# A change to a kernel

A Trainium2 kernel in Tile. Each change is traced through the code before it is run; then its result is given, and at the end why.

## The inputs

From the reference program:

~~~python
D_MODEL = 1024
BATCH = 1
SEQ = 256
DEPTH = 4
N_MIXERS = 3
N_A_LAYERS = (DEPTH + 2) // 3
N_B_LAYERS = (DEPTH + 1) // 3
N_C_LAYERS = DEPTH // 3
RMS_EPS = 1e-6
CONV_W = 3
NA_HEAD_DIM = 64
NA_HEADS = D_MODEL // NA_HEAD_DIM
GRID_W = 64
NA_MAX_ROWS = 8
NA_COLS = 16
NA_QCOLS = 16
NA_SPAN = NA_QCOLS + NA_COLS
HYENA_ORDER = 2
HYENA_BANDS = 16
HYENA_EMB = 1 + 2 * HYENA_BANDS
HYENA_FILTER_HIDDEN = 64
HYENA_DECAY_TARGET = 1e-2
HYENA_FAST_DECAY = 0.3
HYENA_SLOW_DECAY = 1.5
FFN_HIDDEN = ((8 * D_MODEL + 3 * 256 - 1) // (3 * 256)) * 256
DEPTH_2 = 1
N_META = 16
CHUNK = 128
META_PAD = (-N_META) % CHUNK
RET_HEADS = 8
RET_DK = 64
RET_DV = 128
RET_QK_W = RET_HEADS * RET_DK
RET_V_W = RET_HEADS * RET_DV
MLA_HEADS = 8
MLA_Q_RANK = 384
MLA_KV_RANK = 256
MLA_NOPE = 64
MLA_ROPE = 32
MLA_DV = 64
MLA_QK = MLA_NOPE + MLA_ROPE
D_FF = ((-(-8 * D_MODEL // 3) + 255) // 256) * 256
ROPE_BASE = 10000.0
GN_EPS = 1e-5
D_IN = int(sum(SPLIT_SIZES))
def setup_inputs(seed=0):
    out = dict(first_inputs(seed))
    for name, value in second_inputs(seed + 1).items():
        if name != "x":
            out[name + "_2"] = value
    return out
def setup_inputs(seed=0):
    import zlib
    import numpy as np
    out = dict(_drawn_inputs(seed))
    spreads = {}
    factors = {'b_q_norm_g': 8.0,
     'b_k_norm_g': 8.0,
     'b_rpb': 8.0,
     'c_short_b': 7.004,
     'c_f_b1': 8.0,
     'c_f_b2': 8.0,
     'c_f_freq': 8.0,
     'norm_mix_w_2': 8.0,
     'ret_gn_w_2': 8.0,
     'mla_q_norm_w_2': 8.0,
     'mla_kv_norm_w_2': 8.0,
     'norm_ffn_w_2': 7.53}
    for name, (base, spread) in spreads.items():
        noise = np.random.default_rng([zlib.crc32(name.encode()), seed]).standard_normal(out[name].shape)
        drawn = base * np.exp(spread * noise) if base else spread * noise
        out[name] = __import__('jax').numpy.asarray(drawn.astype(out[name].dtype))
    for name, factor in factors.items():
        out[name] = (out[name] * factor).astype(out[name].dtype)
    return out
~~~

## The kernel

This version passes the check below. Parts that the changes do not touch are left out, as marked.

~~~python
import math
from contextlib import ExitStack
import numpy as np
import concourse.bass as bass
import concourse.tile as tile
from concourse import mybir
F32 = mybir.dt.float32
F32R = mybir.dt.float32r
AF = mybir.ActivationFunctionType
ALU = mybir.AluOpType
AX = mybir.AxisListType
PSUM = bass.MemoryType.PSUM
P = 128
T = 256
M = 16
TM = T + M
D = 1024
KD = D // P
# ... lines 19 to 25 left out
def stream_plan(parts):
    plan = []
    def add(name, mat, layer, cols, nk):
        plan.append((name, mat, layer, np.asarray(cols), nk))
    def ffn(i):
        for j in range(KF):
            add(f"g{i}_{j}", "f_w13", i, j * P + R(P), KD)
            add(f"u{i}_{j}", "f_w13", i, FF + j * P + R(P), KD)
        for m in range(KD):
            add(f"d{i}_{m}", "f_w2", i, m * P + R(P), KF)
    def outp(name, mat, layer, nk=KD):
        for m in range(KD):
            add(f"{name}_{m}", mat, layer, m * P + R(P), nk)
    def mixer_a(i, ia):
        for j in range(KD):
            for s, nm in ((1, "c"), (2, "u"), (0, "b")):
                add(f"a{i}{nm}_{j}", "a_w_in", ia, s * D + j * P + R(P), KD)
        outp(f"ao{i}", "a_w_out", ia)
    def mixer_b():
        for half in range(2):
            add(f"bv_{half}", "b_w_qkv", 0, 2 * D + half * 512 + R(512), KD)
            for j in range(half * 4, half * 4 + 4):
                add(f"bq_{j}", "b_w_qkv", 0, j * P + R(P), KD)
# ... lines 49 to 56 stand in the diff
        o = np.cumsum([0, 512, 512, 1024, 1024, 384, 256, 32, 1024, 1024])
        rq, rk, rv, rg, cq, ckv, kr, gr, gm = [int(v) for v in o[:9]]
        w = "w_in_2"
        for j in range(2):
            add(f"ckv_{j}", w, 0, ckv + j * P + R(P), KD)
        for j in range(3):
            add(f"cq_{j}", w, 0, cq + j * P + R(P), KD)
        sw = np.concatenate([R(16) + 16, R(16)])
        add("kr", w, 0, kr + np.concatenate([sw, sw, R(32), R(32)]), KD)
        add("rk_0", w, 0, rk + R(P), KD)
        add("rq_0", w, 0, rq + R(P), KD)
        add("uv", "w_uv_2", 0, R(512), 2)
        for j in range(4):
            if j:
                add(f"rk_{j}", w, 0, rk + j * P + R(P), KD)
                add(f"rq_{j}", w, 0, rq + j * P + R(P), KD)
            add(f"uk_{j}", "w_uk_2", 0, j * P + R(P), 2)
            for h in (2 * j, 2 * j + 1):
                b = 96 * h
                add(f"uq_{h}", "w_uq_2", 0,
                    np.concatenate([b + R(64), b + 64 + R(32), b + 64 + sw]), 3)
                add(f"rv_{h}", w, 0, rv + h * P + R(P), KD)
                add(f"rg_{h}", w, 0, rg + h * P + R(P), KD)
                add(f"gr_{h}", w, 0, gr + h * P + R(P), KD)
                add(f"gm_{h}", w, 0, gm + h * P + R(P), KD)
        for m in range(KD):
            add(f"ro_{m}", "w_ret_out_2", 0, m * P + R(P), KD)
            add(f"mo_{m}", "w_mla_out_2", 0, m * P + R(P), 4)
        outp("wo", "w_o_2", 0)
        for j in range(KF):
            add(f"g4_{j}", "w_ffn_gate_2", 0, j * P + R(P), KD)
            add(f"u4_{j}", "w_ffn_up_2", 0, j * P + R(P), KD)
        for m in range(KD):
            add(f"d4_{m}", "w_ffn_down_2", 0, m * P + R(P), KF)
    for p in parts:
        if p.startswith("f"):
            ffn(int(p[1:]))
        elif p.startswith("a"):
            mixer_a(int(p[1]), int(p[2]))
        elif p == "b":
            mixer_b()
        elif p == "c":
            mixer_c()
        elif p == "s":
            second()
    return plan
PARTS = ("a00", "f0", "b", "f1", "c", "f2", "a31", "f3", "s")
def pack_stream(plan, inp):
    out = []
    for _, mat, layer, cols, nk in plan:
        w = inp[mat]
# ... lines 108 to 113 left out
        out.append(w.reshape(nk, P, len(cols)).transpose(1, 0, 2).reshape(P, -1))
# ... lines 115 to 121 left out
for _name, _w in (("nm", 32), ("nf", 32), ("nm2", 8), ("nf2", 8), ("nfin", 8), ("aconv", 48),
                  ("cw", 72), ("cb", 24), ("skip", 16), ("gnw", 8), ("qn", 3), ("kvn", 2),
# ... lines 124 to 127 left out
def pack_vecs(inp):
# ... lines 129 to 133 left out
    put("nm", feat(inp["norm_mix_g"]))
    put("nf", feat(inp["norm_ffn_g"]))
    put("nm2", feat(inp["norm_mix_w_2"]))
    put("nf2", feat(inp["norm_ffn_w_2"]))
    put("nfin", feat(inp["norm_final_w_2"]))
    put("aconv", feat(inp["a_conv_w"]))
    put("cw", feat(inp["c_short_w"]))
    put("cb", feat(inp["c_short_b"]))
    put("skip", feat(inp["c_f_skip"]))
    put("gnw", feat(inp["ret_gn_w_2"]))
    put("qn", feat(inp["mla_q_norm_w_2"]))
    put("kvn", feat(inp["mla_kv_norm_w_2"]))
    put("bq", np.tile(inp["b_q_norm_g"].reshape(64, 1), (2, 1)))
    put("bk", np.tile(inp["b_k_norm_g"].reshape(64, 1), (2, 1)))
    put("df", np.tile(inp["ret_decay_fwd_2"].reshape(1, 8), (P, 1)))
    put("db", np.tile(inp["ret_decay_bwd_2"].reshape(1, 8), (P, 1)))
    put("b1", inp["c_f_b1"].reshape(64, 1))
    put("b2", inp["c_f_b2"].reshape(64, 1))
    put("fr", inp["c_f_freq"].reshape(64, 1))
    return v
CST = {"ident": 0, "ones": 128, "blk": 256, "center": 384, "perm": 512,
# ... lines 155 to 177 left out
def tables():
    t = np.zeros((P, NTAB), np.float64)
    p = np.arange(P)
    def ang(pos, dim):
        half = dim // 2
        inv = (np.float32(10000.0) ** (-np.arange(half, dtype=np.float32) / np.float32(half)))
# ... lines 184 to 207 left out
def hyena_consts():
# ... lines 209 to 216 left out
    dec = np.exp((-t * deltas).astype(np.float64))
    dec = dec.reshape(P, 2, D)
# ... lines 219 to 236 left out
class Body:
# ... lines 238 to 286 left out
    def aux(self, shape=None):
        t = self.px.tile([P, 512], F32, tag="aux", name="aux")
        return t
    def proj(self, name, xh, xl, n=T):
        acc = self.acc(n)
        nk = self.plan[self.ei][4]
        mm = self.nc.tensor.matmul
        for k, wh, wl in self.weights(name):
            mm(acc, wh, xh[k][:, :n], start=k == 0, stop=False)
            mm(acc, wh, xl[k][:, :n], start=False, stop=False)
            mm(acc, wl, xh[k][:, :n], start=False, stop=k == nk - 1)
        return acc
    def vec(self, name, i=0, n=1, p0=0, p1=P):
        o = VEC[name] + i
        return self.vecs[p0:p1, o:o + n]
    def cst(self, name, n=P):
        o = CST[name]
        src = self.dft if name[0] in "cis" and name not in ("center", "ident") else self.cs
        return src[:, o:o + n]
# ... lines 306 to 308 left out
    def tmp(self, tag, shape=(P, TM), dt=F32, bufs=None):
        kw = {"bufs": bufs} if bufs else {}
        return self.tp.tile(list(shape), dt, tag=tag, name=tag, **kw)
    def ntmp(self, tag):
        return self.np.tile([P, TM], F32, tag=tag, name=tag)
    def setup(self):
# ... lines 315 to 319 left out
        for k in range(KD):
            self.x.append(self.cp.tile([P, TM], F32, tag=f"x{k}", name=f"x{k}"))
# ... lines 322 to 325 left out
        self.xh = [self.cp.tile([P, TM], F32R, tag=f"xh{k}", name=f"xh{k}") for k in range(KD)]
        self.xl = [self.cp.tile([P, TM], F32R, tag=f"xl{k}", name=f"xl{k}") for k in range(KD)]
# ... lines 328 to 330 left out
    def splitop(self, src, hi, lo, g=None, eng=None):
        nc = self.nc
        if g is None:
            nc.scalar.copy(hi, src)
            nc.vector.tensor_tensor(lo, src, hi.bitcast(F32), ALU.subtract)
        else:
            nc.scalar.activation(hi, src, AF.Copy, scale=g)
            nc.vector.scalar_tensor_tensor(lo, src, g, hi.bitcast(F32), ALU.mult, ALU.subtract)
# ... lines 339 to 341 left out
    def feed_norm(self, k):
# ... lines 343 to 350 left out
        if q["split"]:
            self.splitop(src, v(self.xh[k]), v(self.xl[k]), self.vec(q["g"], q["gi"] * KD + k))
        s = self.ntmp("sq")
        nc.scalar.activation(v(s), src, AF.Square)
        if self.sq is None:
# ... lines 356 to 360 left out
    def rsqrt(self, src, out, scale, eps, n, p1=P, preload=False):
# ... lines 362 to 365 left out
        nc.scalar.activation(t, src, AF.Identity, scale=scale, bias=self.eps[:p1, eps:eps + 1])
# ... lines 367 to 369 left out
        nc.scalar.activation(y, b, AF.Exp, scale=-0.5)
# ... lines 371 to 373 left out
        nc.scalar.activation(out, b, AF.Copy, scale=-0.5)
    def end_norm(self):
        n = self.nrm["n"]
        ss = self.aux()
        self.nc.tensor.matmul(ss[:, :n], self.cst("ones"), self.sq[:, :n], start=True, stop=True)
        rb = self.ntmp("rb")
        self.rsqrt(ss[:, :n], rb[:, :n], 1.0 / D, 0, n, preload=True)
        self.rb = rb
        return rb
    def residual(self, name, ops, nxt, perm=False):
        nc = self.nc
        oh, ol = ops
        if nxt:
            self.begin_norm(*nxt)
        for m in range(KD):
            acc = self.proj(f"{name}_{m}", oh, ol)
            x = self.x[m][:, :T]
            if perm:
                x = x.rearrange("p (r c) -> p r c", r=4)
                acc = acc.rearrange("p (c r) -> p r c", r=4)
            nc.vector.tensor_tensor(x, x, acc, ALU.add)
            if nxt:
                self.feed_norm(m)
        if nxt:
            self.end_norm()
    def op_tiles(self, n, width=T):
# ... lines 400 to 406 stand in the diff
        for j in range(KF):
            ag = self.proj(f"g{i}_{j}", self.xh, self.xl)
            au = self.proj(f"u{i}_{j}", self.xh, self.xl)
            g = self.tmp("f_g")[:, :T]
            u = self.tmp("f_u")[:, :T]
            nc.vector.tensor_tensor(g, ag, rb, ALU.mult)
            nc.scalar.activation(g, g, AF.Silu)
# ... lines 414 to 419 stand in the diff
        if b is None:
            nc.scalar.activation(out, src[:, 1:T + 1], AF.Copy, scale=w[1])
        else:
            nc.scalar.activation(out, src[:, 1:T + 1], AF.Identity, scale=w[1], bias=b)
        nc.vector.scalar_tensor_tensor(out, src[:, 0:T], w[0], out, ALU.mult, ALU.add)
        nc.vector.scalar_tensor_tensor(out, src[:, 2:T + 2], w[2], out, ALU.mult, ALU.add)
    def padded(self, tag):
        t = self.tmp(tag, (P, T + 2))
        self.nc.gpsimd.memset(t[:, 0:1], 0.0)
        self.nc.gpsimd.memset(t[:, T + 1:T + 2], 0.0)
        return t
    def mixer_a(self, i, ia, nxt):
        nc = self.nc
        oh, ol = self.op_tiles(KD)
        rb = self.rb[:, :T]
        rb2 = self.tmp("rb2")[:, :T]
        nc.gpsimd.tensor_tensor(rb2, rb, rb, ALU.mult)
        for j in range(KD):
            ac = self.proj(f"a{i}c_{j}", self.xh, self.xl)
            au = self.proj(f"a{i}u_{j}", self.xh, self.xl)
            ab = self.proj(f"a{i}b_{j}", self.xh, self.xl)
            cu = self.padded("a_cu")
            c = self.tmp("a_c")[:, :T]
            y = self.tmp("a_y")[:, :T]
            nc.vector.tensor_tensor(c, ac, rb2, ALU.mult)
            nc.vector.tensor_tensor(cu[:, 1:T + 1], c, au, ALU.mult)
            self.conv3(y, cu, [self.vec("aconv", (ia * 3 + s) * KD + j) for s in range(3)])
            b = self.tmp("a_b")[:, :T]
            nc.vector.tensor_tensor(b, ab, rb, ALU.mult)
            nc.vector.tensor_tensor(y, y, b, ALU.mult)
            self.splitop(y, oh[j], ol[j])
        self.residual(f"ao{i}", (oh, ol), nxt)
    def mixer_b(self, nxt):
        nc, mm = self.nc, self.nc.tensor.matmul
        oh, ol = self.op_tiles(KD)
        rb = self.rb[:, :T]
        rt = self.tmp("b_rt", (P, 2))
        for t in range(2):
            ps = self.aux()
            nc.tensor.transpose(ps[:, :P], rb[:, t * P:(t + 1) * P], self.cst("ident"))
            nc.scalar.copy(rt[:, t:t + 1], ps[:, 0:1])
        v = self.bpool.tile([P, 2, D], F32, tag="b_v", name="b_v", bufs=1)
        self.prest = [self.bpool.tile([P, 512], F32, tag=f"b_pr{i}", name=f"b_pr{i}", bufs=1) for i in range(2)]
        for t in self.prest:
            nc.gpsimd.memset(t, 0.0)
        qk, pp = {}, {}
        for j in range(KD + 2):
            if j < KD:
                if j % 4 == 0:
                    self.values(j // 4, v, rt)
                qk[j] = self.pair_qk(j, rb)
            if 0 <= j - 1 < KD:
                pp[j - 1] = self.pair_softmax(j - 1, *qk.pop(j - 1))
            if j - 2 >= 0:
                self.pair_out(j - 2, pp.pop(j - 2), v, oh[j - 2], ol[j - 2])
        self.residual("bo", (oh, ol), nxt, perm=True)
    def values(self, half, v, rt):
        nc, mm = self.nc, self.nc.tensor.matmul
        av = [self.pa.tile([P, 512], F32, tag="acc", name="acc") for _ in range(2)]
        for k, wh, wl in self.weights(f"bv_{half}", 512):
            for t in range(2):
                s = slice(t * P, (t + 1) * P)
                mm(av[t], self.xh[k][:, s], wh, start=k == 0, stop=False)
                mm(av[t], self.xh[k][:, s], wl, start=False, stop=False)
                mm(av[t], self.xl[k][:, s], wh, start=False, stop=k == KD - 1)
        for t in range(2):
            nc.scalar.activation(v[:, t, half * 512:(half + 1) * 512], av[t], AF.Copy, scale=rt[:, t:t + 1])
    def pair_qk(self, j, rb):
        nc, mm = self.nc, self.nc.tensor.matmul
        s = self.tmp("b_s", (P, 512))
        for i, nm in enumerate(("q", "k")):
            a = self.proj(f"b{nm}_{j}", self.xh, self.xl)
            nc.vector.tensor_tensor(s[:, i * T:(i + 1) * T], a, rb, ALU.mult)
        y = self.tmp("b_y", (P, 512))
        nc.scalar.activation(y, s, AF.Square)
        ss = self.aux()
        mm(ss, self.cst("blk"), y, start=True, stop=True)
# ... lines 497 to 501 left out
        nc.scalar.activation(y, z, AF.Exp, scale=-0.5)
# ... lines 503 to 506 left out
        for i, nm in enumerate(("q", "k")):
            c = slice(i * T, (i + 1) * T)
            o = self.tmp("b_" + nm, (P, T), bufs=3)
            nc.vector.scalar_tensor_tensor(o, s[:, c], self.vec("b" + nm), z[:, c], ALU.mult, ALU.mult)
            out.append(o)
        return out
    def pair_softmax(self, j, q, k):
        nc, mm = self.nc, self.nc.tensor.matmul
        pp = []
        for hh in range(2):
            h0 = hh * 64
            bias = self.bpool.tile([P, 320], F32, tag="b_bias", name="b_bias", bufs=3)
            nc.sync.dma_start(bias, self.a["bias"][2 * j + hh])
            ps = self.aux()
            for t in range(2):
                mm(ps[:, t * 160:(t + 1) * 160], q[h0:h0 + 64, t * P:(t + 1) * P],
                   k[h0:h0 + 64, t * 96:t * 96 + 160], start=True, stop=True)
            sc = self.bpool.tile([P, 2, 160], F32, tag="b_sc", name="b_sc", bufs=4)
            nc.vector.scalar_tensor_tensor(sc.rearrange("p t n -> p (t n)"), ps[:, :320], 0.125 / 4, bias,
                                           ALU.mult, ALU.add)
            st = self.bpool.tile([P, 8], F32, tag="b_st", name="b_st", bufs=4)
# ... lines 528 to 531 left out
            nc.vector.reciprocal(st[:, 4:6], st[:, 2:4])
            for t in range(2):
                nc.vector.tensor_scalar(sc[:, t, :], sc[:, t, :], st[:, 4 + t:5 + t], None, ALU.mult)
            pp.append(sc)
        return pp
    def pair_out(self, j, pp, v, oh, ol):
        nc, mm = self.nc, self.nc.tensor.matmul
        big = self.aux()
        small = self.aux()
        for t in range(2):
            for hh in range(2):
                o = (t * 2 + hh) * P
                nc.tensor.transpose(big[:, o:o + P], pp[hh][:, t, 32 * t:32 * t + P], self.cst("ident"))
                r0 = 0 if t else P
                nc.tensor.transpose(small[:32, o:o + P], pp[hh][:, t, r0:r0 + 32], self.cst("ident"))
        pm = self.bpool.tile([P, 512], F32, tag="b_pm", name="b_pm", bufs=2)
# ... lines 548 to 551 left out
        po = self.aux()
        for t in range(2):
            for hh in range(2):
                o = (t * 2 + hh) * P
                c0 = (2 * j + hh) * 64
                out = po[hh * 64:hh * 64 + 64, t * P:(t + 1) * P]
                mm(out, v[:, t, c0:c0 + 64], pm[:, o:o + P], start=True, stop=False)
                mm(out, v[:, 1 - t, c0:c0 + 64], pr[:, o:o + P], start=False, stop=True)
        self.splitop(po[:, :T], oh, ol)
    def sin(self, out, arg, n):
        nc = self.nc
        k = self.fp.tile([64, n], F32, tag="s_k", name="s_k")
        big = 12582912.0
        nc.vector.tensor_scalar(k, arg, float(1.0 / (2 * math.pi)), big, ALU.mult, ALU.add)
        nc.vector.tensor_scalar(k, k, big, None, ALU.subtract)
        c1 = 6.28125
        c2 = float(np.float32(0.0019340515136718750))
        c3 = float(2 * math.pi - c1 - c2)
        for c in (c1, c2, c3):
            nc.vector.scalar_tensor_tensor(arg, k, -c, arg, ALU.mult, ALU.add)
        pi = 3.1415925
        nc.vector.tensor_scalar(arg, arg, -pi, pi, ALU.max, ALU.min)
        nc.scalar.activation(out, arg, AF.Sin)
    def hyena_filters(self, hp, fp):
# ... lines 576 to 588 stand in the diff
            ps = self.aux()
            mm(ps[:64, :T], w, zt if hid is None else hid, start=True, stop=True)
            arg = fp.tile([64, T], F32, tag="h_arg", name="h_arg", bufs=2)
# ... lines 592 to 633 stand in the diff
                    mm(po[:, s * CB:(s + 1) * CB], self.cst(co), sd[1][:, s, :], start=True, stop=True)
# ... lines 635 to 710 stand in the diff
        cs, sq = [], None
        for i, nm in enumerate(names):
            a = self.proj(nm, self.xh, self.xl, n)
            c = sp.tile([P, TM], F32, tag="s_c", name="s_c", bufs=5)
            nc.vector.tensor_tensor(c[:, :n], a, self.rb[:, :n], ALU.mult)
            s = self.ntmp("sq")
            nc.scalar.activation(s[:, :n], c[:, :n], AF.Square)
            if sq is not None:
                t = self.ntmp("sqs")
                nc.gpsimd.tensor_tensor(t[:, :n], sq[:, :n], s[:, :n], ALU.add)
                s = t
            sq = s
            cs.append(c)
        ss = self.aux()
        nc.tensor.matmul(ss[:, :n], self.cst("ones"), sq[:, :n], start=True, stop=True)
# ... lines 726 to 728 left out
        for i, c in enumerate(cs):
            nc.vector.scalar_tensor_tensor(c[:, :n], c[:, :n], self.vec(gname, i), r[:, :n], ALU.mult, ALU.mult)
            h = sp.tile([P, TM], F32R, tag=f"{tag}h{i}", name=f"{tag}h{i}", bufs=1)
            l = sp.tile([P, TM], F32R, tag=f"{tag}l{i}", name=f"{tag}l{i}", bufs=1)
            self.splitop(c[:, :n], h[:, :n], l[:, :n])
            hi.append(h)
            lo.append(l)
        return hi, lo
    def rope_pair(self, sp, which, j, n):
        nc, mm = self.nc, self.nc.tensor.matmul
        a = self.proj(f"r{which}_{j}", self.xh, self.xl, n)
        s = self.tmp("r_s")[:, :n]
        nc.vector.tensor_tensor(s, a, self.rb[:, :n], ALU.mult)
        ps = self.aux()
        mm(ps[:, :n], self.cst("perm"), s, start=True, stop=True)
        o = sp.tile([P, TM], F32, tag=f"r_{which}", name=f"r_{which}", bufs=2)[:, :n]
        u = self.tmp("r_u")[:, :n]
        nc.vector.tensor_tensor(u, ps[:, :n], self.tab(which + "sin", n), ALU.mult)
# ... lines 747 to 749 left out
    def gate(self, name, out, silu):
        nc = self.nc
        a = self.proj(name, self.xh, self.xl)
        s = self.tmp("g_s")[:, :T]
        nc.vector.tensor_tensor(s, a, self.rb[:, :T], ALU.mult)
        nc.scalar.activation(out, s, AF.Tanh, scale=0.5)
        if silu is None:
# ... lines 757 to 760 left out
    def second(self, tp, nxt):
        nc = self.nc
        rh, rl = self.op_tiles(KD)
        gr = [tp.tile([P, T], F32, tag=f"gr{k}", name=f"gr{k}", bufs=1) for k in range(KD)]
        gm = [tp.tile([P, T], F32, tag=f"gm{k}", name=f"gm{k}", bufs=1) for k in range(KD)]
        mh = [tp.tile([P, T], F32R, tag=f"mh{k}", name=f"mh{k}", bufs=1) for k in range(4)]
        ml = [tp.tile([P, T], F32R, tag=f"ml{k}", name=f"ml{k}", bufs=1) for k in range(4)]
        with self.tc.tile_pool(name="sp", bufs=1) as sp:
            self.tp = sp
            self.heads(sp, rh, rl, gr, gm, mh, ml)
        with self.tc.tile_pool(name="mp", bufs=1) as mp:
            self.tp = mp
            mgh, mgl = self.op_tiles(KD)
            for m in range(KD):
                ar = self.proj(f"ro_{m}", rh, rl)
                am = self.proj(f"mo_{m}", mh, ml)
                nc.vector.tensor_tensor(gr[m], gr[m], ar, ALU.mult)
                nc.vector.tensor_tensor(gm[m], gm[m], am, ALU.mult)
                nc.vector.tensor_tensor(gr[m], gr[m], gm[m], ALU.add)
                self.splitop(gr[m], mgh[m], mgl[m])
            self.residual("wo", (mgh, mgl), nxt)
    def heads(self, sp, rh, rl, gr, gm, mh, ml):
        nc, mm = self.nc, self.nc.tensor.matmul
        rb = self.rb
# ... lines 785 to 787 left out
        nc.scalar.activation(lg, self.vec("df", 0, 16), AF.Exp)
# ... lines 789 to 791 left out
        a = self.proj("kr", self.xh, self.xl, TM)
        s = self.tmp("r_s")
        nc.vector.tensor_tensor(s, a, rb[:, :TM], ALU.mult)
# ... lines 795 to 803 left out
        for t in range(3):
            a = self.pa.tile([P, 512], F32, tag="acc", name="acc")
            s = slice(t * P, (t + 1) * P) if t < 2 else slice(144, 272)
# ... lines 807 to 814 left out
        po = None
        for h in range(8):
            j = h // 2
            if h % 2 == 0:
# ... lines 819 to 821 left out
                po = self.aux()
# ... lines 823 to 827 left out
            a = self.proj(f"uq_{h}", cqh, cql)
            q = sp.tile([P, T], F32, tag="qe", name="qe", bufs=2)
            nc.vector.tensor_tensor(q, a, self.tab("ctab", T), ALU.mult)
            self.mla_head(sp, h, q, kt[h % 2], v, po)
            if h % 2:
                self.splitop(po[:, :T], mh[j], ml[j])
# ... lines 834 to 836 left out
    def mla_head(self, sp, h, q, k, v, po):
        nc, mm = self.nc, self.nc.tensor.matmul
        sc_ = float(96.0 ** -0.5)
        pr = []
        for t in range(2):
            ps = self.aux()
            mm(ps[:, :TM], q[:, t * P:(t + 1) * P], k, start=True, stop=True)
            st = sp.tile([P, 4], F32, tag="m_st", name="m_st", bufs=4)
            p = sp.tile([P, TM], F32, tag="m_p", name="m_p", bufs=3)
            nc.vector.tensor_reduce(st[:, 0:1], ps[:, :TM], AX.X, ALU.max, negate=True)
            nc.vector.tensor_scalar(st[:, 1:2], st[:, 0:1], sc_, None, ALU.mult)
            nc.scalar.activation(p, ps[:, :TM], AF.Exp, bias=st[:, 1:2], scale=sc_, accum_out=st[:, 2:3])
            nc.vector.reciprocal(st[:, 3:4], st[:, 2:3])
            nc.vector.tensor_scalar(p, p, st[:, 3:4], None, ALU.mult)
            pr.append(p)
        big, small = self.aux(), self.aux()
        for kt in range(2):
            for t in range(2):
                o = (kt * 2 + t) * P
                nc.tensor.transpose(big[:, o:o + P], pr[t][:, kt * P:(kt + 1) * P], self.cst("ident"))
        for t in range(2):
            nc.tensor.transpose(small[:32, t * P:(t + 1) * P], pr[t][:, TM - 32:TM], self.cst("ident"))
# ... lines 859 to 863 left out
        out = po[(h % 2) * 64:(h % 2) * 64 + 64, :T]
        c = slice(h * 64, h * 64 + 64)
# ... lines 866 to 868 left out
    def ret_head(self, sp, h, rk, rq, lg, rh, rl):
        nc, mm = self.nc, self.nc.tensor.matmul
        g = sp.tile([P, 400], F32, tag="r_g", name="r_g", bufs=2)
        nc.scalar.activation(g, self.tab("p1", 400), AF.Copy, scale=lg[:, h:h + 1])
        nc.vector.scalar_tensor_tensor(g, self.tab("p2", 400), lg[:, 8 + h:9 + h], g, ALU.mult, ALU.add)
        nc.scalar.activation(g, g, AF.Exp)
        a = self.proj(f"rv_{h}", self.xh, self.xl, TM)
        vf = self.tmp("r_vf")
        nc.vector.tensor_tensor(vf, a, self.rb[:, :TM], ALU.mult)
        ps = self.aux()
        for t in range(2):
            mm(ps[:, t * P:(t + 1) * P], vf[:, t * P:(t + 1) * P], self.cst("center"), start=True, stop=True)
        mm(ps[:16, 256:384], vf[:, T:TM], self.cst("center"), start=True, stop=True)
        v = sp.tile([P, 384], F32, tag="r_v", name="r_v", bufs=2)
        nc.scalar.copy(v[:, :256], ps[:, :256])
        nc.scalar.copy(v[:16, 256:], ps[:16, 256:384])
        r0 = (h % 2) * 64
        s, sm = self.aux(), self.aux()
# ... lines 887 to 890 left out
        sd = sp.tile([P, 3, T], F32, tag="r_sd", name="r_sd", bufs=2)
        for t in range(2):
            nc.vector.tensor_tensor(sd[:, t, :], s[:, t * T:(t + 1) * T], g[:, (1 - t) * P:(1 - t) * P + T], ALU.mult)
        nc.vector.tensor_tensor(sd[:16, 2, :], sm[:16, :T], g[:16, 144:400], ALU.mult)
        po = self.aux()
        mm(po[:, :T], v[:, 0:128], sd[:, 0, :], start=True, stop=False)
        mm(po[:, :T], v[:, 128:256], sd[:, 1, :], start=False, stop=False)
        mm(po[:, :T], v[:16, 256:384], sd[:16, 2, :], start=False, stop=True)
        o2 = self.tmp("r_o2")[:, :T]
        y = self.tmp("r_y")[:, :T]
        nc.scalar.activation(o2, po[:, :T], AF.Square)
        nc.scalar.copy(y, po[:, :T])
        ss = self.aux()
        mm(ss[:, :T], self.cst("ones"), o2, start=True, stop=True)
# ... lines 905 to 908 left out
        self.gate(f"rg_{h}", ga, self.vec("gnw", h))
        nc.vector.tensor_tensor(y, y, ga, ALU.mult)
        self.splitop(y, rh, rl)
    def final(self):
        nc = self.nc
        for k in range(KD):
            o = self.tmp("fin")[:, :T]
            nc.vector.scalar_tensor_tensor(o, self.x[k][:, :T], self.vec("nfin", k), self.rb[:, :T],
# ... lines 917 to 921 left out
    def norm_of(self, part):
        if part[0] == "f":
            i = int(part[1:])
            return ("nf2", 0) if i == 4 else ("nf", i)
        if part[0] == "a":
            return ("nm", int(part[1]))
        if part == "b":
            return ("nm", 1, T, True)
        if part == "c":
# ... lines 931 to 936 stand in the diff
        order = []
        for p in self.parts:
            order.append(p)
            if p == "s":
                order.append("f4")
        self.begin_norm(*self.norm_of(order[0]))
# ... lines 943 to 967 stand in the diff
                self.final()
            else:
                self.dump()
def make_arrays(inp, parts=PARTS):
    plan = stream_plan(parts)
    zt, dec = hyena_consts()
    cs, dft = consts()
    arrays = {
        "w": pack_stream(plan, inp),
        "xt": np.ascontiguousarray(inp["x"][0].T),
        "mt": np.ascontiguousarray(inp["meta_tokens_2"].T),
        "vecs": pack_vecs(inp),
        "cs": cs,
        "dft": dft,
        "tab": tables(),
        "zt": zt,
        "dec": dec,
        "fw1": np.ascontiguousarray(inp["c_f_w1"][0]),
        "fw2": np.ascontiguousarray(inp["c_f_w2"][0]),
        "fw3": np.ascontiguousarray(inp["c_f_w3"][0].reshape(64, 2, 2, D)),
        "bias": pack_bias(inp["b_rpb"]),
# ... lines 989 to 993 left out
def kernel(**inputs):
    import concourse.bacc as bacc
    from concourse.bass_utils import run_bass_kernel_spmd
    inp = {k: np.asarray(v) for k, v in inputs.items()}
    plan, arrays = make_arrays(inp)
# ... lines 999 to 1001 left out
    aps["out"] = nc.dram_tensor("out", (D, T), F32, kind="ExternalOutput").ap()
# ... lines 1003 to 1006 left out
~~~

## The check

Each version is built for the chip and then run in the instruction-level simulator with its race detector on. The run must end, and the outputs must be finite and agree with the reference within bounds. A version can fail by a data race, a semaphore race, a deadlock, NaN or inf, wrong values, a read of memory that it has not written, or a refusal by the build. The simulator fills memory that was never written with NaN and refuses most reads of bytes that still belong to an earlier tile. Tile gives a tile its slot at its first write; tiles of one tag take their slots in the order in which the code first writes them, while other ready work may be reordered; a deadlock over slots is found when the kernel is built.

## Change 1, to the kernel above

~~~diff
--- before.py
+++ after.py
@@ -49,8 +49,8 @@
                 add(f"bk_{j}", "b_w_qkv", 0, D + j * P + R(P), KD)
         outp("bo", "b_w_out", 0)
     def mixer_c():
-        for j in range(KD):
-            for s, nm in ((0, "v"), (1, "x1"), (2, "x2")):
+        for s, nm in ((0, "v"), (1, "x1"), (2, "x2")):
+            for j in range(KD):
                 add(f"c{nm}_{j}", "c_w_in", 0, s * D + j * P + R(P), KD)
         outp("co", "c_w_out", 0)
     def second():
@@ -400,7 +400,7 @@
         oh = [self.tp.tile([P, width], F32R, tag=f"oh{k}", name=f"oh{k}", bufs=1) for k in range(n)]
         ol = [self.tp.tile([P, width], F32R, tag=f"ol{k}", name=f"ol{k}", bufs=1) for k in range(n)]
         return oh, ol
-    def ffn(self, i, nxt):
+    def ffn(self, i, nxt, side=None):
         nc = self.nc
         oh, ol = self.op_tiles(KF)
         rb = self.rb[:, :T]
@@ -414,6 +414,11 @@
             nc.vector.tensor_tensor(u, au, rb, ALU.mult)
             nc.vector.tensor_tensor(u, u, g, ALU.mult)
             self.splitop(u, oh[j], ol[j])
+            if side is not None and j % 2 == 0:
+                next(side, None)
+        if side is not None:
+            for _ in side:
+                pass
         self.residual(f"d{i}", (oh, ol), nxt)
     def conv3(self, out, src, w, b=None):
         nc = self.nc
@@ -576,13 +581,13 @@
         nc, mm, a = self.nc, self.nc.tensor.matmul, self.a
         self.fp = fp
         self.dft = hp.tile([P, NDFT], F32, tag="dft", name="dft")
-        nc.sync.dma_start(self.dft, a["dft"])
-        zt = fp.tile([33, T], F32, tag="h_z", name="h_z", bufs=1)
-        w1 = fp.tile([33, 64], F32, tag="h_w1", name="h_w1", bufs=1)
-        w2 = fp.tile([64, 64], F32, tag="h_w2", name="h_w2", bufs=1)
+        zt = fp.tile([33, T], F32, tag="h_z", name="h_z")
+        w1 = fp.tile([33, 64], F32, tag="h_w1", name="h_w1")
+        w2 = fp.tile([64, 64], F32, tag="h_w2", name="h_w2")
         nc.sync.dma_start(zt, a["zt"])
         nc.sync.dma_start(w1, a["fw1"])
         nc.sync.dma_start(w2, a["fw2"])
+        nc.sync.dma_start(self.dft, a["dft"])
         fr = self.vec("fr", p1=64)
         hid = None
         for w, b in ((w1, "b1"), (w2, "b2")):
@@ -592,42 +597,35 @@
             nc.vector.tensor_scalar(arg, ps[:64, :T], self.vec(b, p1=64), fr, ALU.add, ALU.mult)
             hid = fp.tile([64, T], F32, tag="h_hid", name="h_hid", bufs=2)
             self.sin(hid, arg, T)
-        self.H = {}
+        yield
         CB = 256
+        self.H = [hp.tile([P, 2, 2, D], F32, tag=f"hs{n}", name=f"hs{n}") for n in range(2)]
+        self.hinv = hp.tile([P, 2, KD], F32, tag="hinv", name="hinv")
         for n in range(2):
-            hs = hp.tile([P, 2, D], F32, tag=f"hs{n}", name=f"hs{n}", bufs=1)
-            hd = hp.tile([P, 2, D], F32, tag=f"hd{n}", name=f"hd{n}", bufs=1)
-            self.H[n] = (hs, hd)
             for cb in range(D // CB):
                 c = slice(cb * CB, (cb + 1) * CB)
-                w3 = fp.tile([64, 2, CB], F32, tag="h_w3", name="h_w3")
-                dec = fp.tile([P, 2, CB], F32, tag="h_dec", name="h_dec")
+                w3 = fp.tile([64, 2, CB], F32, tag="h_w3", name="h_w3", bufs=2)
+                dec = fp.tile([P, 2, CB], F32, tag="h_dec", name="h_dec", bufs=2)
                 nc.sync.dma_start(w3, a["fw3"][:, n, :, c])
                 nc.sync.dma_start(dec, a["dec"][:, :, c])
                 wsd = fp.tile([64, 2, CB], F32, tag="h_wsd", name="h_wsd")
-                nc.vector.tensor_tensor(wsd[:, 0, :], w3[:, 0, :], w3[:, 1, :], ALU.add)
-                nc.vector.tensor_tensor(wsd[:, 1, :], w3[:, 0, :], w3[:, 1, :], ALU.subtract)
-                sd = []
+                nc.gpsimd.tensor_tensor(wsd[:, 0, :], w3[:, 0, :], w3[:, 1, :], ALU.add)
+                nc.gpsimd.tensor_tensor(wsd[:, 1, :], w3[:, 0, :], w3[:, 1, :], ALU.subtract)
+                sd, mx = [], []
                 for par in range(2):
                     ps = self.aux()
                     mm(ps, hid[:, par::2], wsd.rearrange("p s c -> p (s c)"), start=True, stop=True)
                     f = fp.tile([P, 2, CB], F32, tag=f"h_f{par}", name=f"h_f{par}")
-                    for s in range(2):
-                        nc.vector.tensor_tensor(f[:, s, :], ps[:, s * CB:(s + 1) * CB], dec[:, par, :], ALU.mult)
+                    nc.vector.tensor_tensor(f, ps.rearrange("p (s c) -> p s c", s=2),
+                                            dec[:, par:par + 1, :].to_broadcast([P, 2, CB]), ALU.mult)
                     if par == 0:
                         nc.gpsimd.memset(f[0:1, 1, :], 0.0)
                     sd.append(f)
-                mx = []
-                for par in range(2):
                     ab = fp.tile([P, 2, CB], F32, tag="h_ab", name="h_ab", bufs=2)
-                    nc.scalar.activation(ab, sd[par], AF.Abs)
-                    nc.vector.tensor_tensor(ab[:, 0, :], ab[:, 0, :], ab[:, 1, :], ALU.max)
+                    nc.scalar.activation(ab, f, AF.Abs)
+                    nc.gpsimd.tensor_tensor(ab[:, 0, :], ab[:, 0, :], ab[:, 1, :], ALU.max)
                     mx.append(ab)
-                nc.vector.tensor_tensor(mx[0][:, 0, :], mx[0][:, 0, :], mx[1][:, 0, :], ALU.add)
-                ps = self.aux()
-                mm(ps[:, :CB], self.cst("ones"), mx[0][:, 0, :], start=True, stop=True)
-                inv = fp.tile([P, CB], F32, tag="h_inv", name="h_inv")
-                nc.vector.reciprocal(inv, ps[:, :CB])
+                nc.gpsimd.tensor_tensor(mx[0][:, 0, :], mx[0][:, 0, :], mx[1][:, 0, :], ALU.add)
                 pe, po = self.aux(), self.aux()
                 for s, (ce, co) in enumerate((("cosE", "cosO"), ("sinE", "sinO"))):
                     mm(pe[:, s * CB:(s + 1) * CB], self.cst(ce), sd[0][:, s, :], start=True, stop=True)
@@ -635,76 +633,95 @@
                 odd = fp.tile([P, 2, CB], F32, tag="h_odd", name="h_odd")
                 nc.scalar.copy(odd.rearrange("p s c -> p (s c)"), po)
                 pev = pe.rearrange("p (s c) -> p s c", s=2)
-                nc.vector.tensor_tensor(hs[:, :, c], pev, odd, ALU.add)
-                nc.vector.tensor_tensor(hd[:, :, c], pev, odd, ALU.subtract)
-                for h in (hs, hd):
-                    for s in range(2):
-                        nc.vector.tensor_tensor(h[:, s, c], h[:, s, c], inv, ALU.mult)
-    def long_conv(self, hp, us, n, g, gates, outs):
+                nc.vector.tensor_tensor(self.H[n][:, 0, :, c], pev, odd, ALU.add)
+                nc.vector.tensor_tensor(self.H[n][:, 1, :, c], pev, odd, ALU.subtract)
+                ps = self.aux()
+                for i in range(2):
+                    mm(ps[:, i * P:(i + 1) * P], mx[0][:, 0, i * P:(i + 1) * P], self.cst("ones"),
+                       start=True, stop=True)
+                nc.vector.reciprocal(self.hinv[:, n, 2 * cb:2 * cb + 2],
+                                     ps[:, :256].rearrange("p (i c) -> p i c", i=2)[:, :, 0])
+                yield
+    def conv_front(self, hp, us, n, g):
         nc, mm = self.nc, self.nc.tensor.matmul
         ps = self.aux()
         for i in range(2):
             for par in range(2):
                 o = par * 256 + i * P
                 nc.tensor.transpose(ps[:, o:o + P], us[i][:, par::2], self.cst("ident"))
-        ut = hp.tile([P, 2, 256], F32, tag="l_ut", name="l_ut")
+        ut = hp.tile([P, 2, 256], F32, tag="l_ut", name="l_ut", bufs=2)
         nc.scalar.copy(ut.rearrange("p a c -> p (a c)"), ps)
         pe, po = self.aux(), self.aux()
         for s, (ce, co) in enumerate((("cosE", "cosO"), ("sinE", "sinO"))):
             mm(pe[:, s * 256:(s + 1) * 256], self.cst(ce), ut[:, 0, :], start=True, stop=True)
             mm(po[:, s * 256:(s + 1) * 256], self.cst(co), ut[:, 1, :], start=True, stop=True)
-        odd = hp.tile([P, 512], F32, tag="l_odd", name="l_odd")
+        odd = hp.tile([P, 512], F32, tag="l_odd", name="l_odd", bufs=2)
         nc.scalar.copy(odd, po)
-        xs = hp.tile([P, 2, 2, 256], F32, tag="l_x", name="l_x", bufs=1)
+        xs = hp.tile([P, 2, 2, 256], F32, tag="l_x", name="l_x")
         nc.vector.tensor_tensor(xs[:, 0].rearrange("p s c -> p (s c)"), pe, odd, ALU.add)
         nc.vector.tensor_tensor(xs[:, 1].rearrange("p s c -> p (s c)"), pe, odd, ALU.subtract)
-        c = slice(g * 256, (g + 1) * 256)
-        ys = hp.tile([P, 2, 2, 256], F32, tag="l_y", name="l_y", bufs=1)
-        m = hp.tile([P, 2, 256], F32, tag="l_m", name="l_m")
-        for d in range(2):
-            h = self.H[n][d]
-            nc.vector.tensor_tensor(ys[:, d], xs[:, d], h[:, 0:1, c].to_broadcast([P, 2, 256]), ALU.mult)
-            for s in range(2):
-                nc.vector.tensor_tensor(m[:, s, :], xs[:, d, 1 - s, :], h[:, 1, c], ALU.mult)
-            nc.vector.tensor_tensor(ys[:, d, 0, :], ys[:, d, 0, :], m[:, 0, :], ALU.subtract)
-            nc.vector.tensor_tensor(ys[:, d, 1, :], ys[:, d, 1, :], m[:, 1, :], ALU.add)
-        yc = hp.tile([P, 2, 2, 256], F32, tag="l_yc", name="l_yc", bufs=1)
+        h = self.H[n][:, :, :, g * 256:(g + 1) * 256]
+        ys = hp.tile([P, 2, 2, 256], F32, tag="l_y", name="l_y")
+        m = hp.tile([P, 2, 2, 256], F32, tag="l_m", name="l_m")
+        for s in range(2):
+            nc.vector.tensor_tensor(ys[:, :, s, :], xs[:, :, s, :], h[:, :, 0, :], ALU.mult)
+            nc.gpsimd.tensor_tensor(m[:, :, s, :], xs[:, :, 1 - s, :], h[:, :, 1, :], ALU.mult)
+        nc.vector.tensor_tensor(ys[:, :, 0, :], ys[:, :, 0, :], m[:, :, 0, :], ALU.subtract)
+        nc.vector.tensor_tensor(ys[:, :, 1, :], ys[:, :, 1, :], m[:, :, 1, :], ALU.add)
+        yc = hp.tile([P, 2, 2, 256], F32, tag="l_yc", name="l_yc", bufs=2)
         nc.vector.tensor_tensor(yc[:, 0], ys[:, 0], ys[:, 1], ALU.add)
-        nc.vector.tensor_tensor(yc[:, 1], ys[:, 0], ys[:, 1], ALU.subtract)
+        nc.gpsimd.tensor_tensor(yc[:, 1], ys[:, 0], ys[:, 1], ALU.subtract)
+        return yc
+    def conv_back(self, hp, yc, us, n, g, gates, outs):
+        nc, mm = self.nc, self.nc.tensor.matmul
+        ps = self.aux()
         for i in range(2):
-            ps = self.aux()
             k = slice(i * P, (i + 1) * P)
             for par, (ic, is_) in enumerate((("icE", "isE"), ("icO", "isO"))):
-                o = ps[:, par * P:(par + 1) * P]
+                o = ps[:, (2 * i + par) * P:(2 * i + par + 1) * P]
                 mm(o, yc[:, par, 0, k], self.cst(ic), start=True, stop=False)
                 mm(o, yc[:, par, 1, k], self.cst(is_), start=False, stop=True)
+        for i in range(2):
             ch = 2 * g + i
+            c = hp.tile([P, T], F32, tag="l_c", name="l_c", bufs=2)
+            nc.scalar.activation(c.rearrange("p (m a) -> p m a", a=2),
+                                 ps[:, i * T:(i + 1) * T].rearrange("p (a m) -> p m a", a=2),
+                                 AF.Copy, scale=self.hinv[:, n, ch:ch + 1])
             y = outs[i]
-            nc.vector.scalar_tensor_tensor(
-                y.rearrange("p (m a) -> p m a", a=2), us[i].rearrange("p (m a) -> p m a", a=2),
-                self.vec("skip", n * KD + ch), ps[:, :T].rearrange("p (a m) -> p m a", a=2), ALU.mult, ALU.add)
+            nc.vector.scalar_tensor_tensor(y, us[i], self.vec("skip", n * KD + ch), c, ALU.mult, ALU.add)
             nc.vector.tensor_tensor(y, y, gates[i], ALU.mult)
     def mixer_c(self, hp, nxt):
         nc = self.nc
         oh, ol = self.op_tiles(KD)
         rb = self.rb[:, :T]
+        def inp(nm, s, j, bufs):
+            a = self.proj(f"c{nm}_{j}", self.xh, self.xl)
+            t = self.padded("c_t")
+            nc.vector.tensor_tensor(t[:, 1:T + 1], a, rb, ALU.mult)
+            y = hp.tile([P, T], F32, tag="c_" + nm, name="c_" + nm, bufs=bufs)
+            self.conv3(y, t, [self.vec("cw", w * 24 + s * KD + j) for w in range(3)],
+                       self.vec("cb", s * KD + j))
+            return y
+        us, yc = {}, {}
         for g in range(4):
-            us, g1, g2 = [], [], []
-            for j in (2 * g, 2 * g + 1):
-                for s, (nm, lst) in enumerate((("v", us), ("x1", g1), ("x2", g2))):
-                    a = self.proj(f"c{nm}_{j}", self.xh, self.xl)
-                    t = self.padded("c_t")
-                    nc.vector.tensor_tensor(t[:, 1:T + 1], a, rb, ALU.mult)
-                    y = hp.tile([P, T], F32, tag=f"c_{nm}{j % 2}", name=f"c_{nm}{j % 2}")
-                    self.conv3(y, t, [self.vec("cw", w * 24 + s * KD + j) for w in range(3)],
-                               self.vec("cb", s * KD + j))
-                    lst.append(y)
-            z1 = [hp.tile([P, T], F32, tag=f"c_z{i}", name=f"c_z{i}") for i in range(2)]
-            self.long_conv(hp, us, 0, g, g1, z1)
-            z2 = [hp.tile([P, T], F32, tag=f"c_y{i}", name=f"c_y{i}") for i in range(2)]
-            self.long_conv(hp, z1, 1, g, g2, z2)
+            us[g] = [inp("v", 0, 2 * g + i, KD) for i in range(2)]
+            yc[g] = self.conv_front(hp, us[g], 0, g) if g < 2 else None
+        zs = {}
+        for g in range(4):
+            g1 = [inp("x1", 1, 2 * g + i, 3) for i in range(2)]
+            zs[g] = [hp.tile([P, T], F32, tag="c_z", name="c_z", bufs=KD) for i in range(2)]
+            self.conv_back(hp, yc.pop(g), us[g], 0, g, g1, zs[g])
+            if g + 2 < 4:
+                yc[g + 2] = self.conv_front(hp, us[g + 2], 0, g + 2)
+        for g in range(4):
+            yc[g] = self.conv_front(hp, zs[g], 1, g) if g < 2 else yc.get(g)
+            g2 = [inp("x2", 2, 2 * g + i, 3) for i in range(2)]
+            ys = [hp.tile([P, T], F32, tag="c_y", name="c_y", bufs=3) for i in range(2)]
+            self.conv_back(hp, yc.pop(g), zs[g], 1, g, g2, ys)
+            if g + 2 < 4:
+                yc[g + 2] = self.conv_front(hp, zs[g + 2], 1, g + 2)
             for i in range(2):
-                self.splitop(z2[i], oh[2 * g + i], ol[2 * g + i])
+                self.splitop(ys[i], oh[2 * g + i], ol[2 * g + i])
         self.residual("co", (oh, ol), nxt)
     def gather_norm(self, sp, names, n, gname, tag):
         nc = self.nc
@@ -931,6 +948,23 @@
             return ("nm", 2)
         if part == "s":
             return ("nm2", 0, TM)
+    def part(self, order, i, side=None, hp=None):
+        p = order[i]
+        last = i + 1 == len(order)
+        nxt = self.norm_of(order[i + 1]) if not last else (("nfin", 0, T, False, False) if p == "f4" else None)
+        with self.tc.tile_pool(name="tp", bufs=2) as tp:
+            self.tp = tp
+            if p[0] == "f":
+                self.ffn(int(p[1:]), nxt, side)
+            elif p[0] == "a":
+                self.mixer_a(int(p[1]), int(p[2]), nxt)
+            elif p == "b":
+                self.bpool = tp
+                self.mixer_b(nxt)
+            elif p == "c":
+                self.mixer_c(hp, nxt)
+            elif p == "s":
+                self.second(tp, nxt)
     def run(self):
         tc = self.tc
         self.setup()
@@ -943,25 +977,22 @@
         for k in range(KD):
             self.feed_norm(k)
         self.end_norm()
-        for i, p in enumerate(order):
-            last = i + 1 == len(order)
-            nxt = self.norm_of(order[i + 1]) if not last else (("nfin", 0, T, False, False) if p == "f4" else None)
-            with tc.tile_pool(name="tp", bufs=2) as tp:
-                self.tp = tp
-                if p[0] == "f":
-                    self.ffn(int(p[1:]), nxt)
-                elif p[0] == "a":
-                    self.mixer_a(int(p[1]), int(p[2]), nxt)
-                elif p == "b":
-                    self.bpool = tp
-                    self.mixer_b(nxt)
-                elif p == "c":
-                    with tc.tile_pool(name="hpool", bufs=1) as hp:
-                        with tc.tile_pool(name="fpool", bufs=1) as fp:
-                            self.hyena_filters(hp, fp)
-                        self.mixer_c(hp, nxt)
-                elif p == "s":
-                    self.second(tp, nxt)
+        i = 0
+        while i < len(order):
+            if "c" in order[i:i + 2]:
+                with tc.tile_pool(name="hpool", bufs=1) as hp:
+                    with tc.tile_pool(name="fpool", bufs=1) as fp:
+                        side = self.hyena_filters(hp, fp)
+                        if order[i] != "c":
+                            self.part(order, i, side=side)
+                            i += 1
+                        else:
+                            for _ in side:
+                                pass
+                    self.part(order, i, hp=hp)
+            else:
+                self.part(order, i)
+            i += 1
         with tc.tile_pool(name="tp", bufs=2) as tp:
             self.tp = tp
             if order[-1] == "f4":
~~~

### Trace

1. The diff in order.
   - `mixer_c` in the plan: the 24 `c_w_in` entries become v 0..7, x1 0..7, x2 0..7.
   - `ffn`: new argument `side`, advanced on even `j` and drained before the residual.
   - `hyena_filters`: becomes a generator. `H[n]` is `[P,2,2,D]`, and `hinv` is `[P,2,KD]`. Some adds and maxes move to gpsimd. `h_w3` and `h_dec` get 2 buffers, and `h_inv` is gone.
   - `long_conv`: splits into `conv_front` and `conv_back`, with doubled `l_ut`, `l_odd`, `l_m` and `l_yc`, and a new `l_c`.
   - `mixer_c`: three loops, with tags `c_v` 8, `c_x1` 3, `c_x2` 3, `c_z` 8, `c_y` 3.
   - `run`/`part`: `hpool` and `fpool` are opened around f1, and `tp` is opened inside them.

2. Does the weight stream match the calls? The first loop takes `cv_0..7` (g=0: 0,1; g=3: 6,7). The second takes `cx1_0..7` and the third `cx2_0..7`, then `co`. The side generator calls `self.aux()` and `mm`, never `self.proj`, so it consumes no entry. The orders agree.

3. Does the generator run fully? The `order` list is a00,f0,b,f1,c,... At i=3 the slice `order[i:i+2]` holds f1 and c, so `side` is made and `part(order,3,side)` runs. KF is 2816/128 = 22, so there are 11 `next` calls against 1+8 = 9 yields. The extra ones return None and the drain finds nothing. Then i=4 runs `part(order,4,hp=hp)`, and the final `i += 1` goes to f2. `self.dft` is assigned at the first `next`, and `ffn` names only "ones" constants, which `cst` takes from `self.cs`. No unassigned name is read.

4. Are the filter values right? For cb=0, `mx[0]` holds the max of two Abs planes plus the other parity. `mm(..., mx[0][:,0,i*P:(i+1)*P], ones)` gives out[c,n] = the sum over partitions of mx[p,c], so column 0 of each 128 block is the sum for channel 128i+c. The reciprocal writes `hinv[:, n, 0:2]`. For cb=3 it writes 6:8. Later `hinv[:, n, ch]` with ch = 2g+i reads the same channel, with channels on partitions. The convolution is linear in H, so the scale may move behind the inverse. The skip term is added after the scale, as before. The zeroing memset still precedes the Abs. Values hold.

5. Engine legality: the gpsimd operands are `w3`, `wsd`, `ab`, `mx`, `xs`, `h`, `m`, `ys`, `yc`, all SBUF. PSUM reads are by scalar or vector, with one PSUM input each (`pev` with SBUF `odd`; `ps` with `dec`). The reciprocal views `[:, :, 0]` as [P,2], which matches its output.

6. Frequency products: `ys[:,:,s] = xs[:,:,s]*h[:,:,0]` and `m[:,:,s] = xs[:,:,1-s]*h[:,:,1]`, with index 1 being sum/difference. The subtract on s=0 and add on s=1 match the old per-`d` code. `l_c` maps `(a m)` to `m a`, the same interleave as before.

7. PSUM in `conv_back`: four groups share one bank, at columns 0,128,256,384. Each group is start then stop before the next starts. The Trainium skill's PSUM page says a start clears the bank's written-bits but not its data, so finished groups survive. `hinv`'s two single matmuls behave alike.

8. Slots of `l_yc` (2): in loop one, yc0 and yc1 are live. In loop two, back0 releases yc0, front2 takes its slot, then back1, front3. In loop three the order is front0, back0, front2, front1, back1, front3, back2, back3. Does front3 block on yc2, which is read later? Slots come from the free pool, and yc1 has been released by back1, so one slot is free. At most two are live.

9. Other slots: `c_v` and `c_z` hold exactly 8 tiles each. `c_x1`, `c_x2` and `c_y` need two at a time from three. `h_hid` makes two tiles in two slots, the second living through all yields. `h_ab` needs both slots per trip, and the matmul of `mx[0]` before the yield ends their use. No cycle appears.

10. Space during f1, where three pools now nest. Per partition, `hp`: `dft` 4 KiB (eight 128-column tables by the names used), `hs0/1` 32, `l_ut` 4, `l_odd` 4, `l_x` 4, `l_y` 4, `l_m` 4, `l_yc` 8, `c_v` 8, `c_x1` 3, `c_x2` 3, `c_z` 8, `c_y` 3, `l_c` 2. That is about 91 KiB.

11. `fp`: `h_z` 1, `h_w1`/`h_w2` 0.5, `h_arg` 2, `h_hid` 2, `s_k` 1, `h_w3` 4, `h_dec` 4, `h_wsd` 2, `h_f0/1` 4, `h_ab` 4, `h_odd` 2. That is about 26.5 KiB. `tp` for the FFN: 44 operand tiles of 1 KiB, plus `f_g` and `f_u` twice at 1088 bytes, about 48 KiB. The nest sums to about 166 KiB.

12. Before the change, the nest at c was `tp` about 18, `hp` about 64 and `fp` about 23, near 106 KiB, while the FFN `tp` stood alone. So the peak with `hpool` open grows by about 60 KiB. Does it fit? The Trainium skill's SBUF page gives about 208 KiB usable, leaving about 42 KiB for everything persistent.

13. Persistent and printed: `x`, `xh`, `xl` are 24 tiles of 1088 bytes, 25.5 KiB. `cs` is at least 2.5, `vecs` over 1, and `sq`, `sqs`, `rb` at least 3.2 at one buffer each. That is already about 32 KiB. The tables read by `self.tab` include two of 400 columns, over 3 KiB if resident. The weight buffers supply `wh` and `wl`; one 8-block matrix is 4 KiB for each part. With any double buffering that is 16 KiB, which passes the limit. The setup and `weights` lines are left out, so the exact total cannot be formed.

14. Could the mixer's `l_*` and `c_*` tiles escape the count during f1? They belong to `hpool`, which stays open beneath `fpool` and `tp`. If a pool's extent covers all its tags, the full 91 KiB counts. If space were taken only as tiles are written, f1 would need about 36+26.5+48, near 111 KiB, and fit. The printed lines do not settle this, though an enclosing pool laid out under inner ones would normally have a fixed extent.

15. Weighing: stream order, arithmetic, slots, banks and engine rules all close. What stays open is space: `hpool` + `fpool` + the FFN `tp` come to about 166 KiB, beside persistent tiles and weight buffers that plausibly exceed 42 KiB. The forecast is a refusal for lack of SBUF when the kernel is built, with a pass as the alternative if the pools or hidden buffers are smaller than they look.

Verdict before the run: the build refuses it (chance of passing: 42 in 100).

### Result

The version was refused by the build.

~~~text
AssertionError: tensor_tensor on nc.gpsimd: max with in0 dt.float32, in1 dt.float32 and out dt.float32 has no Pool-engine datapath: with a floating-point out the Pool engine runs only pow, or add, subtract and mult on floating-point inputs (neuron-cc: NCC_IBIR766 "the Pool engine only supports pow/add/subtract/mult for float TensorTensor", or NCC_IXCG966 / NCC_IXCG083 when in0 is a 32- or 64-bit integer); use nc.vector.tensor_tensor
  line 987, in run: self.part(order, i, side=side)
  line 958, in part: self.ffn(int(p[1:]), nxt, side)
  line 418, in ffn: next(side, None)
  line 626, in hyena_filters: nc.gpsimd.tensor_tensor(ab[:, 0, :], ab[:, 0, :], ab[:, 1, :], ALU.max)
~~~

## Trying a fix

The message says that the Pool engine has no datapath for `max` on float32 inputs and output: with a floating-point output it runs only pow, add, subtract and mult. The line is `nc.gpsimd.tensor_tensor(ab[:, 0, :], ab[:, 0, :], ab[:, 1, :], ALU.max)` in `hyena_filters`, reached from the first filter block when `ffn` calls `next(side, None)`. Change 1 moved this max from `nc.vector`. Step 5 of the trace checked only that the gpsimd operands lie in SBUF, not the operation. The repair has to run the maximum on an engine that has it, with the same operands, so only the engine of this line goes back. The other gpsimd `tensor_tensor` lines that are printed, on `wsd`, `mx`, `m`, `yc`, `rb2` and `sqs`, use add, subtract or mult and may stay.

~~~diff
--- before.py
+++ after.py
@@ -624,5 +624,5 @@
                     ab = fp.tile([P, 2, CB], F32, tag="h_ab", name="h_ab", bufs=2)
                     nc.scalar.activation(ab, f, AF.Abs)
-                    nc.gpsimd.tensor_tensor(ab[:, 0, :], ab[:, 0, :], ab[:, 1, :], ALU.max)
+                    nc.vector.tensor_tensor(ab[:, 0, :], ab[:, 0, :], ab[:, 1, :], ALU.max)
                     mx.append(ab)
                 nc.gpsimd.tensor_tensor(mx[0][:, 0, :], mx[0][:, 0, :], mx[1][:, 0, :], ALU.add)
~~~

The vector engine ran this same maximum before the change, so the refusal should go, and the remaining gpsimd arithmetic is of kinds that the message allows. Operands, slots and values stay as traced. The build stopped before the whole layout was shown to fit, so the open risk is space: about 166 KiB for the nested `hpool`, `fpool` and `tp`, beside persistent tiles and weight buffers whose lines are left out. That keeps the chance moderate. Chance of passing: 66 in 100.

The patched version was refused by the build.

~~~text
ValueError: Not enough space for pool "tp" with 48.25 kb per partition, max_allocated=0 in MemoryType.SB. There was 0.375 kb per partition left
  Pool allocated at kernel.py:955
  line 1035, in kernel: build(tc, aps, plan)
  line 1023, in build: with ExitStack() as ctx:
~~~

### A second try, on top of the first

The first fault is gone; the build now reaches the space fault it hid, forecast in step 15. Pool "tp", opened in `part`, wants 48.25 KiB and 0.375 is left, so 47.875 is missing. That is f1: 44 operand tiles of 1 KiB plus four of 1088 bytes. Change 1 opened `hpool` and `fpool` around it. `hpool` holds `dft`, `hs0`, `hs1` and `hinv`, about 36 KiB, which must outlive f1; but also 30 KiB of `l_*` and 25 of `c_*` tiles, written only in `mixer_c`. The repair can keep those 55 KiB unreserved during f1. A pool of their own, opened only around the `mixer_c` call, does that without cutting a buffer or the overlap with f1; `mixer_c` uses its `hp` argument for nothing else.

~~~diff
--- before.py
+++ after.py
@@ -963,5 +963,6 @@
                 self.mixer_b(nxt)
             elif p == "c":
-                self.mixer_c(hp, nxt)
+                with self.tc.tile_pool(name="mcpool", bufs=1) as wp:
+                    self.mixer_c(wp, nxt)
             elif p == "s":
                 self.second(tp, nxt)
~~~

By the count, `hpool` and `fpool` took 117.6 KiB, so 118 is available. During f1 the nest becomes 36.1 + 26.5 + 48.25, near 111 KiB. During c, with `fpool` closed, it is 36.1 + 55 + about 18, near 109 KiB. Both fit with some 7 KiB or more to spare. `self.H`, `hinv` and `dft` stay in `hpool`. The remaining risk is a fault not yet reached, in slots or values, though steps 4 to 9 find none. Chance of passing: 80 in 100.

The patched version passed the check.

The run confirms that both refusals are gone and that the outputs agree; the patched version was not run on a chip. The patch cures both faults for the check. It gives up the Pool engine for this one max, while the filter work still lies beside f1. The 118 KiB rests on `dft` at 4 KiB, a left-out width. The 7 KiB margin in f1 does not, because `dft` counts on both sides: 0.375 KiB left and 55 KiB moved out, less the 48.25 KiB of `tp`. No run tested the second hunk without the first.

## Why change 1 failed

The first rule comes from the build's message: a float `tensor_tensor` on the Pool engine may use only pow, add, subtract or mult. Before the change `nc.vector` ran the max, which kept the line legal.

The second rule comes from the second refusal: an open pool reserves the space of all its tags for its whole extent, also while none of its tiles is written, so pools open together must fit together. Before the change `hpool` and `fpool` were opened only for part c, and the `tp` of f1 had been closed by then.

On a chip. The build refuses this version, so no program exists and nothing reaches a chip.

The trace in hindsight. The forecast of a refusal was right, and space was a real fault, but not the first one met. Step 5 missed the first: "Engine legality: the gpsimd operands are" lists memories and never tests the operation, so step 15's "engine rules" do not all close.

The second refusal bears out steps 10 to 12 and 15. It also settles step 14's question: `hpool` counted in full during f1. Step 13 could not form the total from the left-out lines. By the count in the second try, about 118 KiB was left for the three pools, so of the 208 KiB in step 12 about 90 were taken by the rest, where step 12 asked for 42 at most. Slots, values and banks, steps 4 and 6 to 9, hold in the passing run.

To carry over. When a change moves a `tensor_tensor` from the Vector engine to the Pool engine, check the ALU operation against the dtypes as well as the operands' memory: with a float output the message allows only pow, or add, subtract and mult on float inputs. When it opens a pool around more code, add all the pool's tags to every pool open inside it. If the sum does not fit, tiles needed only later can have a pool of their own.
